# A change to a kernel

A Trainium2 kernel in raw Bass. Each change is traced through the code before it is run; then its result is given, and at the end why.

## The inputs

From the reference program:

~~~python
D_MODEL = 1024
BATCH = 1
SEQ = 512
DEPTH = 1
DEC_BATCH = 8
DEC_SEQ = 4
PAST_LEN = 1024
PAGE_SIZE = 128
EPS = 1e-6
NEG_INF = -1e30
FORCE_SCORE = 1e4
GDN_HEADS = 4
GDN_DK = 128
GDN_DV = 128
GDN_CONV = 4
GDN_CHUNK = 64
NSA_HEADS = 8
NSA_KV_HEADS = 2
NSA_HD = 64
NSA_GROUP = NSA_HEADS // NSA_KV_HEADS
CMP_BLOCK = 32
SEL_BLOCK = 64
SEL_TOPK = 16
WINDOW = 512
SEL_QBLOCK = 64
WIN_QBLOCK = 128
N_KV_STREAMS = 4
REL_BUCKETS = 32
REL_MAX_DIST = 2048
PEER_HEADS = 8
PEER_NKEYS = 128
PEER_EXPERTS = PEER_NKEYS * PEER_NKEYS
PEER_QDIM = 128
PEER_TOPK = 16
PEER_TBLOCK = 256
GDN_QK = GDN_HEADS * GDN_DK
GDN_V = GDN_HEADS * GDN_DV
GDN_CONV_CH = 2 * GDN_QK + GDN_V
NSA_Q = NSA_HEADS * NSA_HD
NSA_KV = NSA_KV_HEADS * NSA_HD
MIX_WIDTH = GDN_V + NSA_Q
OFF_CONV = 0
OFF_Z = OFF_CONV + GDN_CONV_CH
OFF_B = OFF_Z + GDN_V
OFF_A = OFF_B + GDN_HEADS
OFF_NQ = OFF_A + GDN_HEADS
OFF_NKV = OFF_NQ + NSA_Q
OFF_NWIN = OFF_NKV + N_KV_STREAMS * NSA_KV
~~~

The reference program's inputs, by name, type and shape:

~~~text
x_prompt: float32 [1, 512, 1024]
x_sample: float32 [8, 4, 1024]
cache_nsa_kv: float32 [1, 80, 128, 4, 2, 64]
page_table: int32 [8, 8]
state_win_kv: float32 [1, 8, 512, 2, 2, 64]
state_conv: float32 [1, 8, 3, 1536]
state_gdn: float32 [1, 8, 4, 128, 128]
norm1: float32 [1, 1024]
w_in: float32 [1, 1024, 3360]
gdn_conv_w: float32 [1, 4, 1536]
gdn_a_log: float32 [1, 4]
gdn_dt_bias: float32 [1, 4]
gdn_norm: float32 [1, 128]
nsa_q_norm: float32 [1, 64]
nsa_k_norm: float32 [1, 3, 64]
rel_bias: float32 [32, 8]
w_o: float32 [1, 1024, 1024]
norm2: float32 [1, 1024]
peer_wq: float32 [1, 1024, 1024]
peer_subkeys: float32 [1, 8, 2, 128, 64]
peer_u: float32 [1, 16384, 1024]
peer_v: float32 [1, 16384, 1024]
~~~

## The kernel

This version passes the check below. Parts that the changes do not touch are left out, as marked.

~~~python
from contextlib import ExitStack
import math
import numpy as np
import concourse.bass as bass
from concourse import mybir
F32 = mybir.dt.float32
BF16 = mybir.dt.bfloat16
U32 = mybir.dt.uint32
I32 = mybir.dt.int32
ALU = mybir.AluOpType
ACT = mybir.ActivationFunctionType
AX = mybir.AxisListType
P = 128
D_MODEL = 1024
KD = D_MODEL // P
SEQ = 512
DEC_BATCH = 8
DEC_SEQ = 4
NSAMP = DEC_BATCH * DEC_SEQ
TOK = SEQ + NSAMP
TILES = SEQ // P + 1
ROWS = [P] * (TILES - 1) + [NSAMP]
EPS = 1e-6
NEG = -1e30
GH = 4
CONV_CH = 1536
CT = CONV_CH // P
TAPS = 4
COLS = 1824
C_Z, C_B, C_A, C_NQ, C_KV, C_WIN, C_G = 0, 512, 516, 520, 1032, 1544, 1800
IN_DIM = CONV_CH + COLS
CP = TAPS - 1 + SEQ
CS = TAPS - 1 + DEC_SEQ
CW = CP + DEC_BATCH * CS
class Chain:
    def __init__(self, eng, sem):
        self.eng, self.sem, self.n = eng, sem, 0
    def __call__(self, ins):
        self.n += 1
        ins.then_inc(self.sem, 1)
        self.eng.wait_ge(self.sem, self.n)
class Shared:
    pass
class scope:
    def __init__(self, nc, ctx, tag, side="left", light=False):
        self.nc, self.ctx, self.tag, self.sems, self.side, self.light = nc, ctx, tag, [], side, light
        ctx.callback(self.close)
    def sb(self, name, shape, dtype=F32):
        return self.ctx.enter_context(self.nc.sbuf_tensor(f"{self.tag}_{name}", shape, dtype, side=self.side))
    def ps(self, name, shape, dtype=F32):
        return self.ctx.enter_context(self.nc.psum_tensor(f"{self.tag}_{name}", shape, dtype))
    def sem(self, name):
        self.sems.append(self.nc.alloc_semaphore(f"{self.tag}_{name}"))
        return self.sems[-1]
    def close(self):
        if self.sems:
            self.nc.clear_and_free_semaphores(self.sems)
            self.nc.all_engine_barrier(sem_only=self.light)
def project_stage(nc, I, O, S):
    with ExitStack() as ctx:
# ... lines 61 to 74 left out
        HALF = TOK // 2
# ... lines 76 to 85 left out
        def x_rows(m):
            return I["x_prompt"][0, m * P:(m + 1) * P, :] if m < TILES - 1 else \
                I["x_sample"].rearrange("b t d -> (b t) d")
        block = ctx.enter_context(nc.Block())
        @block.sync
        def _(sp):
            w = I["w_in"][0].rearrange("(k p) n -> p k n", p=P)
            for m in range(2, TILES):
                sp.wait_ge(xs_ok, m - 1)
                sp.dma_start(x[0:ROWS[m], m % 2, :], x_rows(m)).then_inc(x_in[m % 2], 16)
            for n in range(CT // 4):
                if n >= 2:
                    sp.wait_ge(mm_ok, len(jobs) - CT + 4 * (n - 1))
                sp.dma_start(w_conv[:, n % 2, :, :], w[:, :, 512 * n:512 * n + 512]).then_inc(wc_in[n % 2], 16)
        @block.gpsimd
        def _(pool):
            pool.memset(S.conv_in[:, :, 0:TAPS - 1], 0.0).then_inc(pad_ok, 1)
        @block.scalar
        def _(act):
            def normalise(m):
                r = ROWS[m]
                act.wait_ge(x_in[m % 2], 16 * (m // 2 + 1))
                if m >= 1:
                    act.wait_ge(sq_ok, m)
                act.activation(junk[0:r, :], x[0:r, m % 2, :], ACT.Square,
                               accum_out=sq[0:r, m:m + 1]).then_inc(sq_ok, 1)
                act.wait_ge(ms_ok, m + 1)
                act.activation(rt[0:r, m:m + 1], ms[0:r, m:m + 1], ACT.Sqrt).then_inc(root_ok, 1)
            normalise(0)
            for j, (kind, m, c) in enumerate(jobs):
                if kind == "t" and c == 0 and m + 1 < TILES:
                    normalise(m + 1)
                if j % 2 == 0:
                    act.wait_ge(mm_ok, j + 1)
                    if kind == "t":
                        n = min(512, COLS - c)
                        act.activation(S.h_tok[0:ROWS[m], m, c:c + n], acc[j % 4][0:ROWS[m], 0:n],
                                       ACT.Copy).then_inc(out_a, 1)
                    else:
                        act.activation(S.conv_in[:, c, TAPS - 1:TAPS - 1 + HALF], acc[j % 4][:, 0:HALF],
                                       ACT.Copy).then_inc(out_a, 1)
        @block.vector
        def _(dve):
# ... lines 129 to 165 left out
        def _(pe):
            def turn(m):
                r = ROWS[m]
                pe.wait_ge(xs_ok, m + 1)
                for g in range(2):
                    n = 2 * m + g
                    if n >= 2:
                        pe.wait_ge(tp_used, n - 1)
                    for k in range(4):
                        mm = pe.transpose(tp[n % 2][:, k, 0:r],
                                          xs[0:r, m % 2, (4 * g + k) * P:(4 * g + k + 1) * P],
                                          S.ident[0:r, 0:r])
                    mm.then_inc(tp_ok, 1)
            turn(0)
            for j, (kind, m, c) in enumerate(jobs):
                if kind == "t" and c == 512 and m + 1 < TILES:
                    turn(m + 1)
                if j >= 4:
                    pe.wait_ge(out_v if j % 2 else out_a, (j - 4) // 2 + 1)
                if kind == "t":
                    n = min(512, COLS - c)
# ... lines 187 to 206 left out
LEVELS = int(math.log2(P))
SAMPLE_LEVELS = int(math.log2(DEC_SEQ))
# ... lines 209 to 223 left out
        def _(sp):
            for m in range(2):
                sp.dma_start(S.x[:, m, :], I["x_prompt"][0, m * P:(m + 1) * P, :]).then_inc(S.x_in[m], 16)
            sp.dma_start(S.gain[:, :], I["norm1"].to_broadcast([P, D_MODEL])).then_inc(S.gain_in, 16)
            w = I["w_in"][0].rearrange("(k p) n -> p k n", p=P)
            for k in range(KD):
                sp.dma_start(S.w_tok[:, k, :], w[:, k, CONV_CH:IN_DIM]).then_inc(S.w_in[k], 16)
# ... lines 231 to 290 left out
def conv_stage(nc, I, O, S):
    TAIL = 3 + DEC_BATCH * 3
    W = CW - 3
# ... lines 294 to 311 left out
        def _(sp):
            sp.dma_start(rows28[0:TAPS, :], I["gdn_conv_w"][0]).then_inc(rows_in, 16)
            sp.dma_start(rows28[TAPS:, :], I["state_conv"][0].rearrange("b s c -> (b s) c"))\
                .then_inc(rows_in, 16)
            sp.wait_ge(tailr_ok, 3)
            sp.dma_start(O["conv_prompt"][0, 0], tail_r[0:3, :]).then_inc(stored, 16)
            sp.dma_start(O["conv_sample"][0].rearrange("b s c -> (b s) c"), tail_r[3:TAIL, :])\
                .then_inc(stored, 16)
            sp.wait_ge(stored, 32)
# ... lines 321 to 373 left out
            def silu(c):
                act.wait_ge(taps_ok, c + 1)
                act.activation(S.cs[:, c, 0:SEQ], tmp[:, c % 2, 0:SEQ], ACT.Silu).then_inc(silu_ok, 1)
                src = tmp[:, c % 2, CP:CW].rearrange("p (b s) -> p b s", s=CS)[:, :, 0:DEC_SEQ]
                act.activation(S.cs[:, c, SEQ:TOK].rearrange("p (b t) -> p b t", t=DEC_SEQ), src,
                               ACT.Silu).then_inc(silu_ok, 1)
# ... lines 380 to 390 left out
        def _(pool):
            for c in range(8):
                pool.wait_ge(silu_ok, 2 * (c + 1))
                pool.tensor_tensor(sqs[:, c, :], S.cs[:, c, :], S.cs[:, c, :], ALU.mult).then_inc(sq_ok, 1)
def delta_stage(nc, I, O, S):
    NP = TILES - 1
    SM = TILES - 1
    QS = P ** -0.5
    with ExitStack() as ctx:
# ... lines 400 to 410 left out
        LM = a.sb("LM", [P, 2, GH, P])
        Y = S.h_tok[:, 0:2, C_Z:C_Z + GH * P].rearrange("p x (h n) -> p x h n", h=GH)
# ... lines 413 to 419 left out
        LMJ = a.sb("lmj", [P, P], BF16)
# ... lines 421 to 439 left out
        before = [max([i for i in range(q) if items[i][1] == items[q][1]], default=None) if q else None
                  for q in range(len(items))]
        scan = list(range(NP)) + [SM]
        @block.sync
        def _(sp):
            sp.dma_start(gn[:, :], I["gdn_norm"].to_broadcast([P, P])).then_inc(small_in, 16)
            sp.dma_start(alog[:, :], I["gdn_a_log"].to_broadcast([P, GH])).then_inc(small_in, 16)
            sp.dma_start(dtb[:, :], I["gdn_dt_bias"].to_broadcast([P, GH])).then_inc(small_in, 16)
            sp.dma_start(s0[:, :, :, :], I["state_gdn"][0].rearrange("b h k v -> k b h v")).then_inc(s0_in, 16)
            sp.wait_ge(st_ok, NP * GH)
            sp.dma_start(O["gdn_prompt"][0, 0].rearrange("h k v -> k h v"), st[:, :, :]).then_inc(stored, 16)
            sp.wait_ge(sst_ok, GH * 2)
            sp.dma_start(O["gdn_sample"][0].rearrange("b h k v -> k b h v"), s0[:, :, :, :])\
                .then_inc(stored, 16)
            sp.wait_ge(stored, 32)
# ... lines 455 to 573 left out
        def _(act):
# ... lines 575 to 587 left out
            for m in range(TILES):
                r = ROWS[m]
                act.wait_ge(knT_mm, m + 1)
                act.activation(knT[:, m, :, 0:r], pb[6][:, :, 0:r], ACT.Copy).then_inc(knT_ok, 1)
                act.wait_ge(diff_ok, m + 1)
                for h in range(GH):
# ... lines 594 to 598 left out
            for q, (lv, m) in enumerate(items):
                r = ROWS[m]
                act.wait_ge(y_mm, q + 1)
                if q >= 2:
                    act.wait_ge(uy_mm, q - 1)
                act.activation(Y[0:r, q % 2, :, 0:r], pb[q % 2][0:r, :, 0:r], ACT.Copy).then_inc(y_sb, 1)
            for n, m in enumerate(scan):
                r = ROWS[m]
                act.wait_ge(vn_mm, n + 1)
                if n >= 2:
                    act.wait_ge(ds_mm, n - 1)
                act.activation(Y[0:r, n % 2, :, :], pb[2][0:r, :, :], ACT.Copy).then_inc(vn_sb, 1)
                act.wait_ge(o_ok, n + 1)
                for h in range(GH):
# ... lines 613 to 618 left out
            for m in range(TILES):
                r = ROWS[m]
                act.wait_ge(ogT_mm, m + 1)
                act.activation(S.mixT[:, 0:GH, m * P:m * P + r], pb[m % 2][:, :, 0:r], ACT.Copy).then_inc(og_out, 1)
        @block.gpsimd
        def _(pool):
# ... lines 625 to 646 left out
            for q, (lv, m) in enumerate(items):
# ... lines 648 to 654 left out
                pool.tensor_tensor(LM[0:r, q % 2, :, 0:r], L[0:r, m, :, 0:r], hb(S.join[0:r, lv, 0:r], r, r), ALU.mult)\
                    .then_inc(lm_ok, 1)
            pool.wait_ge(lm_ok, TILES + len(items))
            for m in range(TILES):
                r = ROWS[m]
# ... lines 660 to 677 left out
        def _(pe):
# ... lines 679 to 730 left out
            def y_product(q):
                lv, m = items[q]
                r = ROWS[m]
                pe.wait_ge(lm_ok, TILES + q + 1)
                pe.wait_ge(ut_ok, TILES if before[q] is None else TILES + before[q] + 1)
                if q >= 2:
                    pe.wait_ge(y_sb, q - 1)
                for h in range(GH):
                    mm = pe.matmul(pb[q % 2][0:r, h, 0:r], LM[0:r, q % 2, h, 0:r], U[0:r, m, h, 0:r],
                                   start=True, stop=True)
                mm.then_inc(y_mm, 1)
            y_product(0)
            for q, (lv, m) in enumerate(items):
# ... lines 744 to 755 left out
                mm.then_inc(uy_mm, 1)
            pe.wait_ge(ut_ok, TILES + len(items))
            pe.wait_ge(x_ok, 4)
            pe.wait_ge(kd_ok, TILES)
# ... lines 760 to 812 left out
NH = 8
HD = 64
GROUPS = 2
PH = NH // GROUPS
NB = SEQ // 32
REL_BUCKETS = 32
PAST = 1024
D_MAX = PAST + DEC_SEQ - 1
TABLE = D_MAX + P
WIN = 512
WTABLE = WIN + DEC_SEQ - 1
SCALE = HD ** -0.5
NK = PAST // P
CB = PAST // 32
PAGES = PAST // P
SEQS = 4
FLOOR = -1e29
def bucket_starts():
    d = np.arange(D_MAX + 1)
    exact = REL_BUCKETS // 2
    df = np.maximum(d, 1).astype(np.float32)
    far = exact + (np.log(df / np.float32(exact)) / np.float32(math.log(2048 / exact))
                   * np.float32(REL_BUCKETS - exact)).astype(np.int32)
    b = np.where(d < exact, d, np.minimum(far, REL_BUCKETS - 1))
    return [int(x) for x in np.searchsorted(b, np.arange(b[-1] + 2))]
def keys_stage(nc, I, O, S, scratch):
    NG = 18
    W = NG * HD
    with ExitStack() as ctx:
# ... lines 842 to 868 left out
        def dram(t, offset, dims):
            return bass.AP(t.tensor, offset, dims)
# ... lines 871 to 945 left out
            def keep_kT(m):
                dve.wait_ge(kT_mm, m + 1)
                dve.tensor_copy(S.kT[:, :, m * P:m * P + ROWS[m]], pk[m % 2][:, 0:2, 0:ROWS[m]]).then_inc(kT_ok, 1)
# ... lines 949 to 989 left out
        def _(act):
# ... lines 991 to 1004 left out
            for m in range(TILES):
                r = ROWS[m]
                act.wait_ge(qT_mm, m + 1)
                act.activation(S.qT[:, :, m * P:m * P + r], pT[m % 2][:, :, 0:r], ACT.Copy).then_inc(qT_ok, 1)
            for h in range(0, NH, 2):
                act.wait_ge(back_mm, h + 1)
                act.activation(S.bias[:, h, :], pb[0][:, :], ACT.Copy).then_inc(back_a, 1)
        @block.gpsimd
        def _(pool):
# ... lines 1014 to 1026 left out
        def _(pe):
# ... lines 1028 to 1048 left out
            for h in range(NH):
                if h >= 2:
                    pe.wait_ge(back_v if h % 2 else back_a, h // 2)
                pe.matmul(pb[h % 2][:, :], turn[:, :], back[:, h, :], start=True, stop=True).then_inc(back_mm, 1)
def load_windows(sp, I, S, bb, b):
    sp.dma_start(S.win[:, b, :, :], I["state_win_kv"][0, SEQS * bb + b].rearrange(
        "(k p) s g d -> p k (s g d)", p=P)).then_inc(S.win_in[b], 16)
def gather_pages(pool, I, S, bb, b):
    cache = I["cache_nsa_kv"][0].rearrange("n p s g d -> (n p) (s g d)")
    for n in range(PAGES):
        c = (SEQS * bb + b) * PAGES + n
        pool.indirect_dma_start(S.pages[:, b, n, :], None, cache,
                                bass.IndirectOffsetOnAxis(S.page_row[:, c:c + 1], 0)).then_inc(S.page_in[b], 16)
def attend_prompt_stage(nc, I, O, S):
    NQ = TILES - 1
    with ExitStack() as ctx:
# ... lines 1065 to 1085 left out
        V_COL = (C_KV + 3 * P, C_WIN + P)
# ... lines 1087 to 1091 left out
        def _(sp):
            sp.dma_start(table[:, :], I["page_table"].rearrange("b n -> (b n)").unsqueeze(0)
                         .to_broadcast([P, DEC_BATCH * PAGES])).then_inc(table_in, 16)
            for b in range(SEQS):
                load_windows(sp, I, S, 0, b)
        @block.gpsimd
        def _(pool):
            pool.iota(row[:, :], [[0, 1]], base=0, channel_multiplier=1).then_inc(row_ok, 1)
            pool.wait_ge(page_row_ok, 1)
            for b in range(SEQS):
                gather_pages(pool, I, S, 0, b)
        @block.tensor
        def _(pe):
            def scores(i):
                qt, h = items[i]
                g, j = h // PH, h % PH
                rows, nk = slice(g * HD, (g + 1) * HD), (qt + 1) * P
                for br in range(2):
                    if i >= 1:
                        pe.wait_ge(lg_ok, 2 * (i - 1) + br + 1)
                    pe.matmul(p_s[br][:, 0:nk], S.qT[rows, j, qt * P:(qt + 1) * P], S.kT[rows, br, 0:nk],
                              start=True, stop=True).then_inc(s_mm, 1)
            def turn(i):
                qt, h = items[i]
                for br in range(2):
                    pe.wait_ge(e_ok, 2 * i + br + 1)
                    if i >= 1:
                        pe.wait_ge(t_ok, 2 * (i - 1) + br + 1)
                    for kt in range(qt + 1):
                        mm = pe.transpose(p_t[br][:, kt, :], lg[:, i % 2, br, kt * P:(kt + 1) * P], S.ident[:, :])
                    mm.then_inc(t_mm, 1)
            def values(i):
                qt, h = items[i]
                g = h // PH
                if h == 0 and qt >= 1:
                    pe.wait_ge(o_ok, qt)
                for br in range(2):
                    pe.wait_ge(t_ok, 2 * i + br + 1)
                    for kt in range(qt + 1):
                        c = V_COL[br] + g * HD
                        mm = pe.matmul(p_o[br][:, h, :], pt[:, i % 2, br, kt, :], S.h_tok[:, kt, c:c + HD],
                                       start=(kt == 0), stop=(kt == qt))
                mm.then_inc(pv_mm, 1)
# ... lines 1135 to 1148 left out
            def to_mix(qt):
                pe.wait_ge(o_ok, qt + 1)
                o = oc[:, 0, :, :].rearrange("p h d -> p (h d)")
                for j in range(4):
                    mm = pe.transpose(p_c[:, j, :], o[:, j * P:(j + 1) * P], S.ident[:, :])
                mm.then_inc(oT_mm, 1)
            n = len(items)
            compressed(0)
            for i in range(n + 2):
# ... lines 1158 to 1161 left out
                if 1 <= i <= n:
                    turn(i - 1)
                if i >= 2 and items[i - 2][1] == NH - 1:
                    to_mix(items[i - 2][0])
                    if i < n:
                        compressed(items[i][0])
        @block.vector
        def _(dve):
# ... lines 1170 to 1177 left out
            def compressed(qt):
                nb = 4 * (qt + 1)
                dve.wait_ge(c_mm, qt + 1)
                sc = p_c[:, 0, :].rearrange("p (h n) -> p h n", h=NH)[:, :, 0:nb]
                y0 = SEQ - P - qt * P + 31
                l = lc[:, :, 0:nb]
                step(dve.tensor_tensor(l, sc, S.bias[:, :, y0:y0 + 32 * (nb - 1) + 1:32], ALU.add))
                step(dve.tensor_reduce(mc[:, :], l, AX.X, ALU.max))
                step(dve.tensor_scalar(mc[:, :], mc[:, :], FLOOR, None, ALU.max))
                dve.tensor_tensor(l, l, mc[:, :].unsqueeze(2).to_broadcast([P, NH, nb]), ALU.subtract).then_inc(c_lg, 1)
                dve.wait_ge(c_e, qt + 1)
                dve.tensor_reduce(sm[:, qt, 2, :], l, AX.X, ALU.add).then_inc(c_ok, 1)
            def logits(i):
                qt, h = items[i]
                nk = (qt + 1) * P
                for br in range(2):
                    dve.wait_ge(s_mm, 2 * i + br + 1)
                    if i >= 2:
                        dve.wait_ge(t_mm, 2 * (i - 2) + br + 1)
                    dve.tensor_tensor_reduce(lg[:, i % 2, br, 0:nk], p_s[br][:, 0:nk], S.bias[:, h, SEQ - nk:SEQ],
                                             1.0, FLOOR, ALU.add, ALU.max, mx[:, qt, h, br:br + 1]).then_inc(lg_ok, 1)
                dve.wait_ge(lg_ok, 2 * i + 2)
                dve.tensor_scalar(nm[:, qt, h, :], mx[:, qt, h, :], -1.0, None, ALU.mult).then_inc(nm_ok, 1)
            def copy_turned(i):
                qt, h = items[i]
                dve.wait_ge(t_mm, 2 * i + 2)
                if i >= 2:
                    dve.wait_ge(pv_mm, i - 1)
                dve.wait_ge(t_ok, 2 * i + 1)
                dve.tensor_copy(pt[:, i % 2, 1, 0:qt + 1, :], p_t[1][:, 0:qt + 1, :]).then_inc(t_ok, 1)
            def combine(qt):
# ... lines 1209 to 1223 left out
                dve.tensor_tensor(oc[:, 0, :, :], oc[:, 0, :, :], oc[:, 2, :, :], ALU.add).then_inc(o_ok, 1)
            n = len(items)
            compressed(0)
            for i in range(n + 2):
                if i < n:
                    logits(i)
                if i >= 2 and items[i - 2][1] == NH - 1:
                    combine(items[i - 2][0])
                if 1 <= i <= n:
                    copy_turned(i - 1)
                if 2 <= i < n and items[i - 2][1] == NH - 1:
                    compressed(items[i][0])
        @block.scalar
        def _(act):
            def compressed(qt):
                nb = 4 * (qt + 1)
                l = lc[:, :, 0:nb]
                act.wait_ge(c_lg, qt + 1)
                act.activation(l, l, ACT.Exp).then_inc(c_e, 1)
                act.wait_ge(ct_mm, qt + 1)
                act.activation(pct[:, :], p_c[:, 1, :], ACT.Copy).then_inc(ct_ok, 1)
            def exps(i):
                qt, h = items[i]
                nk = (qt + 1) * P
                act.wait_ge(nm_ok, i + 1)
                for br in range(2):
                    act.activation(lg[:, i % 2, br, 0:nk], lg[:, i % 2, br, 0:nk], ACT.Exp,
                                   bias=nm[:, qt, h, br:br + 1], accum_out=sm[:, qt, br, h:h + 1]).then_inc(e_ok, 1)
            def copy_turned(i):
                qt, h = items[i]
                act.wait_ge(t_mm, 2 * i + 1)
                if i >= 1:
                    act.wait_ge(t_ok, 2 * i)
                if i >= 2:
                    act.wait_ge(pv_mm, i - 1)
                act.activation(pt[:, i % 2, 0, 0:qt + 1, :], p_t[0][:, 0:qt + 1, :], ACT.Copy).then_inc(t_ok, 1)
            def to_mix(qt):
                act.wait_ge(oT_mm, qt + 1)
                act.activation(S.mixT[:, GH:KD, qt * P:(qt + 1) * P], p_c[:, :, :], ACT.Copy).then_inc(oT_ok, 1)
            n = len(items)
            compressed(0)
            for i in range(n + 2):
                if i < n:
                    exps(i)
                if 1 <= i <= n:
                    copy_turned(i - 1)
                if i >= 2 and items[i - 2][1] == NH - 1:
                    to_mix(items[i - 2][0])
                    if i < n:
                        compressed(items[i][0])
def attend_sample_stage(nc, I, O, S):
    NEW = NSAMP
    NQB = SEQS
    VS, VC = 3 * P, P
    A_USES, D_USES = 2 * NQB + 3, 2 * NQB + 2
    LO, HI = 1, 15
    with ExitStack() as ctx:
# ... lines 1281 to 1310 left out
        def new_v(c):
            return S.h_tok[0:NEW, TILES - 1, c:c + P]
        @block.sync
        def _(sp):
            for b in range(NQB):
                sp.wait_ge(win_in[b], 16)
                sp.wait_ge(pv_mm, b + 1)
                load_windows(sp, I, S, 1, b)
        @block.gpsimd
        def _(pool):
            for b in range(NQB):
                pool.wait_ge(page_in[b], 16 * PAGES)
                pool.wait_ge(pv_mm, b + 1)
                gather_pages(pool, I, S, 1, b)
# ... lines 1325 to 1353 left out
            def scores(bb, b):
                i = NQB * bb + b
                q = S.qbd[:, i, :, :, :].rearrange("p g j t -> p (g j t)")
                rows = slice(32 * b, 32 * b + 32)
                pe.wait_ge(a_ok, A_USES * bb + 2 * b + 2)
                pe.wait_ge(d_ok, D_USES * bb + 2 * b + 2)
                for h in range(2):
                    pe.matmul(p_s[h][rows, :], q, kT[:, b % 2, 512 * h:512 * h + 512], start=True, stop=True)
                pe.matmul(p_w[rows, :], q, kwT[:, b % 2, :], start=True, stop=True)
                mm = pe.matmul(p_n[rows, 2, :], q, kc[:, b % 2, :], start=True, stop=True)
                mm.then_inc(s_mm, 1)
# ... lines 1365 to 1484 left out
        def _(act):
            for bb in range(2):
                for b in range(NQB):
# ... lines 1488 to 1491 left out
                    act.activation(kT[:, b % 2, 0:512].rearrange("p (n c) -> p n c", c=P), p_t[0][:, :, :],
                                   ACT.Copy).then_inc(a_ok, 1)
                    act.wait_ge(a_mm, ua + 2)
                    act.activation(kwT[:, b % 2, :].rearrange("p (n c) -> p n c", c=P), p_t[0][:, :, :],
                                   ACT.Copy).then_inc(a_ok, 1)
                act.wait_ge(c_lg, bb + 1)
                act.activation(lc[:, :], lc[:, :], ACT.Exp, bias=nm[:, 0:1], accum_out=sm[:, 0:1]).then_inc(c_e, 1)
# ... lines 1499 to 1502 left out
                act.wait_ge(a_mm, ua + 1)
                act.activation(pts[:, 0:4, :], p_t[0][:, :, :], ACT.Copy).then_inc(a_ok, 1)
                act.wait_ge(a_mm, ua + 2)
                act.activation(ptw[:, :, :], p_t[0][:, :, :], ACT.Copy).then_inc(a_ok, 1)
                act.wait_ge(a_mm, ua + 3)
                c0 = SEQ + NQB * DEC_SEQ * bb
                for par in range(2):
                    rows = slice(par * HD, (par + 1) * HD)
                    src = p_t[0][rows, 0, :].rearrange("p (b j q t) -> p q j b t", b=NQB, j=4, q=2, t=DEC_SEQ)
                    last = act.activation(S.mixT[rows, GH:KD, c0:c0 + NQB * DEC_SEQ].rearrange(
                        "p j (b t) -> p j b t", t=DEC_SEQ), src[:, par], ACT.Copy)
                last.then_inc(a_ok, 1)
PEERS = 8
KEYS = 128
TOPK = 16
PICKS = PEERS * TOPK
FAR = -3e38
BATCH = 16
UNITS = SEQ + NSAMP
QUADRANTS = P // NSAMP
U_SLOTS, V_SLOTS, D_SLOTS = 8, 6, 4
W_LAG, D_LAG, C_LAG, Y_LAG = 2, 19, 20, 24
class Experts:
    def __init__(self, nc, ctx, I, O, S):
        self.I, self.O, self.S = I, O, S
        a = scope(nc, ctx, "ex", side="right", light=True)
        self.u = a.sb("u", [P, U_SLOTS, D_MODEL])
        self.v = a.sb("v", [P, V_SLOTS, D_MODEL])
        self.xn = a.sb("xn", [P, 2, D_MODEL])
        self.hres = a.sb("hres", [P, 3, D_MODEL])
        self.pick = a.sb("pick", [P, 2, PICKS], U32)
        self.gate = a.sb("gate", [P, 2, PICKS])
        self.diag = a.sb("diag", [P, D_SLOTS, P])
        self.spread = a.sb("spread", [P, NSAMP])
        self.dots, self.ge, self.w = (a.sb(n, [P, 2, BATCH]) for n in ("dots", "ge", "w"))
        self.keys = a.sb("keys", [P, PEERS, 2, KEYS])
        self.gain = a.sb("gain", [P, D_MODEL])
        self.out = a.ps("out", [P, 2, 512])
        self.u_in = [a.sem(f"u_in{i}") for i in range(U_SLOTS)]
        self.v_in = [a.sem(f"v_in{i}") for i in range(V_SLOTS)]
        self.ready, self.spread_in, self.spread_ok = (a.sem(n) for n in ("ready", "spread_in", "spread_ok"))
        self.dot_ok, self.ge_ok, self.w_ok, self.diag_ok, self.v_used, self.y_ok = (a.sem(n) for n in (
            "dot_ok", "ge_ok", "w_ok", "diag_ok", "v_used", "y_ok"))
        self.y_out = [a.sem(f"y_out{i}") for i in range(3)]
        self.n_pool = self.n_dve = self.n_act = self.n_pe = 0
        self.n_u = self.n_v = 0
    def tile(self, n):
        m = min(n // P, TILES - 1)
        return m, n - m * P
    def last(self, m):
        return UNITS if m == TILES - 1 else (m + 1) * P
    def picked(self, eng, n):
        m, k = self.tile(n)
        if k == 0:
            eng.wait_ge(self.ready, m + 1)
            if m == TILES - 1:
                eng.wait_ge(self.spread_in, 16 * (3 * QUADRANTS - 1))
    def pool(self, pool, upto):
        for n in range(self.n_pool, upto):
            while self.n_u < min(n + 1 + U_SLOTS, UNITS):
                j = self.n_u
                m, k = self.tile(j)
                self.picked(pool, j)
                if j >= U_SLOTS:
                    pool.wait_ge(self.dot_ok, j - U_SLOTS + 1)
                pool.indirect_dma_start(self.u[:, j % U_SLOTS, :], None, self.I["peer_u"][0],
                                        bass.IndirectOffsetOnAxis(self.pick[:, m % 2, k:k + 1], 0))\
                    .then_inc(self.u_in[j % U_SLOTS], 16)
                self.n_u += 1
            while self.n_v < min(n + 1 - C_LAG + V_SLOTS, UNITS):
                j = self.n_v
                m, k = self.tile(j)
                if j >= V_SLOTS:
                    pool.wait_ge(self.v_used, j - V_SLOTS + 1)
                pool.indirect_dma_start(self.v[:, j % V_SLOTS, :], None, self.I["peer_v"][0],
                                        bass.IndirectOffsetOnAxis(self.pick[:, m % 2, k:k + 1], 0))\
                    .then_inc(self.v_in[j % V_SLOTS], 16)
                self.n_v += 1
        self.n_pool = max(upto, self.n_pool)
    def dve(self, dve, upto):
        for n in range(self.n_dve, upto):
            if n < UNITS:
                m, k = self.tile(n)
                self.picked(dve, n)
                s = n % U_SLOTS
                dve.wait_ge(self.u_in[s], 16 * (n // U_SLOTS + 1))
                if n % BATCH == 0 and n >= 2 * BATCH:
                    dve.wait_ge(self.ge_ok, n // BATCH - 1)
                at = n % BATCH
                dve.tensor_tensor_reduce(self.u[:, s, :], self.u[:, s, :], self.xn[:, m % 2, :], 1.0, 0.0,
                                         ALU.mult, ALU.add, self.dots[:, n // BATCH % 2, at:at + 1])\
                    .then_inc(self.dot_ok, 1)
            b = (n - W_LAG) // BATCH - 1
            if b >= 0 and (n - W_LAG) % BATCH == 0 and b * BATCH < UNITS:
                m, k = self.tile(b * BATCH)
                dve.wait_ge(self.ge_ok, b + 1)
                if b >= 2:
                    dve.wait_ge(self.diag_ok, BATCH * (b - 1))
                dve.tensor_tensor(self.w[:, b % 2, :], self.ge[:, b % 2, :], self.gate[:, m % 2, k:k + BATCH],
                                  ALU.mult).then_inc(self.w_ok, 1)
            for m in range(TILES):
                if n == self.last(m) - 1 + Y_LAG:
                    r = ROWS[m]
                    dve.wait_ge(self.v_used, self.last(m))
                    dve.tensor_tensor(self.hres[0:r, m % 3, :], self.out[0:r, :, :].rearrange("p a b -> p (a b)"),
                                      self.hres[0:r, m % 3, :], ALU.add).then_inc(self.y_ok, 1)
        self.n_dve = max(upto, self.n_dve)
    def act(self, act, upto):
        for n in range(self.n_act, upto):
            b = n // BATCH
            if n < UNITS and n % BATCH == BATCH - 1:
                act.wait_ge(self.dot_ok, BATCH * (b + 1))
                if b >= 2:
                    act.wait_ge(self.w_ok, b - 1)
                act.activation(self.ge[:, b % 2, :], self.dots[:, b % 2, :], ACT.Gelu).then_inc(self.ge_ok, 1)
            j = n - D_LAG
            if 0 <= j < UNITS:
                m, k = self.tile(j)
                if j % BATCH == 0:
                    act.wait_ge(self.w_ok, j // BATCH + 1)
                if j == 0:
                    act.wait_ge(self.spread_ok, 1)
                if j >= D_SLOTS:
                    act.wait_ge(self.v_used, j - D_SLOTS + 1)
                r = ROWS[m]
                shape = self.S.ident[:, :] if m < TILES - 1 else self.spread[:, :]
                act.activation(self.diag[:, j % D_SLOTS, 0:r], shape, ACT.Copy,
                               scale=self.w[:, j // BATCH % 2, j % BATCH:j % BATCH + 1]).then_inc(self.diag_ok, 1)
        self.n_act = max(upto, self.n_act)
    def pe(self, pe, upto):
        for n in range(self.n_pe, upto):
            j = n - C_LAG
            if 0 <= j < UNITS:
                m, k = self.tile(j)
                r, s = ROWS[m], j % V_SLOTS
                pe.wait_ge(self.diag_ok, j + 1)
                pe.wait_ge(self.v_in[s], 16 * (j // V_SLOTS + 1))
                if k == 0 and m >= 1:
                    pe.wait_ge(self.y_ok, m)
                for half in range(2):
                    mm = pe.matmul(self.out[0:r, half, :], self.diag[:, j % D_SLOTS, 0:r],
                                   self.v[:, s, half * 512:half * 512 + 512], start=(k == 0),
                                   stop=(j == self.last(m) - 1))
                mm.then_inc(self.v_used, 1)
        self.n_pe = max(upto, self.n_pe)
    def store(self, sp, m):
        dst = self.O["y_prompt"][0, m * P:(m + 1) * P, :] if m < TILES - 1 else \
            self.O["y_sample"].rearrange("b t d -> (b t) d")
        sp.wait_ge(self.y_ok, m + 1)
        sp.dma_start(dst, self.hres[0:ROWS[m], m % 3, :]).then_inc(self.y_out[m % 3], 16)
    def stored(self, sp, m):
        sp.wait_ge(self.y_out[m % 3], 16 * (m // 3 + 1))
ENDS = [P * (m + 1) for m in range(TILES - 1)] + [UNITS + Y_LAG]
def route_stage(nc, I, O, S, ex, m, n0, n1):
    r, par = ROWS[m], m % 2
    sample = m == TILES - 1
    at = lambda share: n0 + int(share * (n1 - n0))
    with ExitStack() as ctx:
        a = scope(nc, ctx, f"r{m}", light=True)
        w_o = a.sb("w", [P, KD, D_MODEL])
        wq = ex.u if m == 0 else w_o
        xnT = a.sb("xnT", [P, KD, P])
        qT = a.sb("qT", [P, PEERS, P])
# ... lines 1666 to 1673 left out
        pos = a.sb("pos", [P, PEERS, TOPK], U32)
        half = a.sb("half", [P, 2, PEERS, TOPK], U32)
        halff = a.sb("halff", [P, 2, PEERS, TOPK])
        eid = a.sb("eid", [P, 2, PEERS, TOPK])
        sq, ms, rt, rstd, tot = (a.sb(n, [P, k]) for n, k in (
            ("sq", 1), ("ms", 1), ("rt", 1), ("rstd", 1), ("tot", PEERS)))
        if sample:
            gate_s, pick_s = a.sb("gate_s", [NSAMP, PICKS]), a.sb("pick_s", [NSAMP, PICKS], U32)
            gate, pick = gate_s[:, :], pick_s[:, :]
        else:
            gate, pick = ex.gate[:, par, :], ex.pick[:, par, :]
        gate = gate.rearrange("p (h k) -> p h k", h=PEERS)
        hres, xn = ex.hres[0:r, m % 3, :], ex.xn[0:r, par, :]
        acc = [a.ps(f"acc{i}", [P, 512]) for i in range(2)]
        psc = [acc[i][:, :].rearrange("p (h n) -> p h n", n=KEYS) for i in range(2)]
# ... lines 1689 to 1700 left out
        def _(sp):
# ... lines 1702 to 1704 left out
            if m >= 3:
                ex.store(sp, m - 3)
                ex.stored(sp, m - 3)
            sp.dma_start(hres, I["x_prompt"][0, m * P:(m + 1) * P, :] if not sample else
                         I["x_sample"].rearrange("b t d -> (b t) d")).then_inc(x_in, 16)
            if m == 0:
                sp.dma_start(ex.gain[:, :], I["norm2"].to_broadcast([P, D_MODEL])).then_inc(gain_in, 16)
                sp.dma_start(sub.rearrange("n h (c d) -> n h c d", c=2),
                             I["peer_subkeys"][0].rearrange("h c n d -> n h c d")).then_inc(sub_in, 16)
            else:
                sp.wait_ge(mm_ok, 1)
            w = I["peer_wq"][0].rearrange("(k p) n -> p k n", p=P)
# ... lines 1717 to 1728 left out
        def _(pe):
# ... lines 1730 to 1735 left out
            for part in range(2):
                for k in range(KD):
                    if part == 0 and k % 2 == 0:
                        pe.wait_ge(w_in[k // 2], 16)
                    mm = pe.matmul(acc[part][0:r, :], S.mixT[:, k, m * P:m * P + r],
# ... lines 1741 to 1753 left out
            for g in range(2):
                for h in range(4):
                    for k in range(KD):
                        if h == 0 and g == 0 and k % 2 == 0:
                            pe.wait_ge(wq_in[k // 2], 16)
                        c = (4 * g + h) * P
# ... lines 1760 to 1777 left out
        def _(dve):
# ... lines 1779 to 1792 left out
            for part in range(2):
                c = slice(part * 512, part * 512 + 512)
                last = dve.tensor_tensor(hres[:, c], acc[part][0:r, :], hres[:, c], ALU.add)
            last.then_inc(h_ok, 1)
            dve.wait_ge(sq_ok, 1)
# ... lines 1798 to 1801 left out
            if m == 0:
                dve.wait_ge(gain_in, 16)
            dve.scalar_tensor_tensor(out=xn, in0=hres, scalar=rstd[0:r, 0:1], in1=ex.gain[0:r, :],
                                     op0=ALU.mult, op1=ALU.mult).then_inc(xn_ok, 1)
            ex.dve(dve, at(0.2))
# ... lines 1807 to 1809 left out
            def best(vals, n, src, places, since, until):
                share = lambda i: at(since + (until - since) * i / 5)
                for i0, lo in ((0, 0), (3, 8)):
                    for i in range(n):
                        last = dve.max(vals(i)[:, lo:lo + 8], src(i))
                    step(last)
                    ex.dve(dve, share(i0 + 1))
                    for i in range(n):
                        last = dve.max_index(places(i)[:, lo:lo + 8], vals(i)[:, lo:lo + 8], src(i))
                    step(last)
                    ex.dve(dve, share(i0 + 2))
                    if lo == 0:
                        for i in range(n):
                            last = dve.match_replace(src(i), vals(i)[:, 0:8], src(i), FAR)
                        step(last)
                        ex.dve(dve, share(i0 + 3))
            dve.wait_ge(sc_ok, 4)
            best(lambda i: val[0:r, i, :], 2 * PEERS, lambda i: sc[0:r, i, :], lambda i: where[0:r, i, :], 0.4, 0.65)
            f = where[0:r, :, :].rearrange("p (h c) k -> p h c k", c=2)
            dve.tensor_scalar(wf[0:r, 0, :, :], f[:, :, 0, :], float(KEYS), None, ALU.mult)
            dve.tensor_copy(wf[0:r, 1, :, :], f[:, :, 1, :])
            v = val[0:r, :, :].rearrange("p (h c) k -> p h c k", c=2)
            shape = [r, PEERS, TOPK, TOPK]
            step(dve.tensor_tensor(cand[0:r, :, :, :], v[:, :, 0, :].unsqueeze(3).to_broadcast(shape),
                                   v[:, :, 1, :].unsqueeze(2).to_broadcast(shape), ALU.add))
            best(lambda h: top[0:r, h, :], PEERS, lambda h: cand[0:r, h, :, :].rearrange("p a b -> p (a b)"),
                 lambda h: pos[0:r, h, :], 0.65, 0.8)
            if m >= 2:
                dve.wait_ge(ex.v_used, ex.last(m - 2))
            step(dve.tensor_tensor(gate, top[0:r, :, :], top[0:r, :, 0:1].to_broadcast([r, PEERS, TOPK]), ALU.subtract))
            dve.sem_inc(top_ok, 1)
            step(dve.tensor_scalar(half[0:r, 0, :, :], pos[0:r, :, :], 4, None, ALU.logical_shift_right))
            step(dve.tensor_scalar(half[0:r, 1, :, :], pos[0:r, :, :], TOPK - 1, None, ALU.bitwise_and))
            step(dve.tensor_copy(halff[0:r, :, :, :], half[0:r, :, :, :]))
            for c in range(2):
                step(dve.tensor_tensor(cand[0:r], halff[0:r, c, :, :].unsqueeze(3).to_broadcast(shape),
                                       S.index16[0:r, :].unsqueeze(1).unsqueeze(1).to_broadcast(shape), ALU.is_equal))
                step(dve.tensor_tensor(cand[0:r], cand[0:r], wf[0:r, c, :, :].unsqueeze(2).to_broadcast(shape), ALU.mult))
                step(dve.tensor_reduce(eid[0:r, c, :, :], cand[0:r], AX.X, ALU.add))
                ex.dve(dve, at(0.85 + 0.05 * c))
            dve.wait_ge(exp_ok, 1)
            step(dve.tensor_reduce(tot[0:r, :], gate, AX.X, ALU.add))
            step(dve.reciprocal(tot[0:r, :], tot[0:r, :]))
            step(dve.tensor_tensor(gate, gate, tot[0:r, :].unsqueeze(2).to_broadcast([r, PEERS, TOPK]), ALU.mult))
# ... lines 1854 to 1857 left out
        def _(act):
            ex.act(act, at(0.1))
            act.wait_ge(h_ok, 1)
            act.activation(big[0:r, 0:D_MODEL], hres, ACT.Square, accum_out=sq[0:r, :]).then_inc(sq_ok, 1)
            act.wait_ge(ms_ok, 1)
            act.activation(rt[0:r, :], ms[0:r, :], ACT.Sqrt).then_inc(root_ok, 1)
            ex.act(act, at(0.2))
            act.wait_ge(tp_mm, 1)
            act.activation(xnT[:, 0:4, 0:r], tp[0][:, :, 0:r], ACT.Copy).then_inc(tp_a, 1)
            ex.act(act, at(0.3))
            for g in range(2):
                act.wait_ge(q_mm, g + 1)
                act.activation(qT[:, 4 * g:4 * g + 4, 0:r], pq[g][:, :, 0:r], ACT.Copy).then_inc(q_ok, 1)
                ex.act(act, at(0.35 + 0.05 * g))
            for n in range(4):
                act.wait_ge(sc_mm, n + 1)
                act.activation(sc[0:r, 4 * n:4 * n + 4, :], psc[n % 2][0:r, :, :], ACT.Copy).then_inc(sc_ok, 1)
            ex.act(act, at(0.8))
            act.wait_ge(top_ok, 1)
# ... lines 1877 to 1879 left out
        def _(pool):
            ex.pool(pool, n1)
# ... lines 1882 to 1885 left out
        def _(sp):
            for m in range(TILES - 3, TILES):
                ex.store(sp, m)
            for m in range(TILES - 3, TILES):
                ex.stored(sp, m)
        @block.gpsimd
        def _(pool):
            ex.pool(pool, ENDS[-1])
        @block.vector
        def _(dve):
            ex.dve(dve, ENDS[-1])
        @block.scalar
        def _(act):
            ex.act(act, ENDS[-1])
        @block.tensor
        def _(pe):
            ex.pe(pe, ENDS[-1])
def shared_constants(nc, ctx, S):
    a = scope(nc, ctx, "sc")
    S.ident = a.sb("ident", [P, P])
    S.index16 = a.sb("index16", [P, TOPK])
# ... lines 1907 to 1922 left out
def shared_weights(nc, ctx, S):
    a = scope(nc, ctx, "sw")
    S.x, S.gain = a.sb("x", [P, 2, D_MODEL]), a.sb("gain", [P, D_MODEL])
    S.x_in, S.gain_in = [a.sem(f"x_in{i}") for i in range(2)], a.sem("gain_in")
    S.w_tok = a.sb("w_tok", [P, KD, COLS])
    S.w_in = [a.sem(f"w_in{k}") for k in range(KD)]
def shared_delta(nc, ctx, S):
    a = scope(nc, ctx, "sg")
    S.cs = a.sb("cs", [P, CT, TOK])
    S.zs = a.sb("zs", [P, TILES, 512])
    S.nrm = a.sb("nrm", [P, TILES, 8])
# ... lines 1934 to 1946 left out
def shared_pages(nc, ctx, S):
    a = scope(nc, ctx, "sp")
    S.pages = a.sb("pages", [P, SEQS, PAGES, 4 * P])
    S.win = S.conv_in[:, :, :].rearrange("p c w -> p (c w)")[:, 0:SEQS * 4 * 2 * P]\
        .rearrange("p (b k c) -> p b k c", b=SEQS, k=4)
    S.page_in = [a.sem(f"page_in{i}") for i in range(SEQS)]
    S.win_in = [a.sem(f"win_in{i}") for i in range(SEQS)]
def scratch_tensors(nc):
    return {n: nc.dram_tensor(f"scratch_{n}", s, d, kind="Internal").ap() for n, s, d in (
        ("tab", [4, NH, TABLE], F32), ("tabw", [4, NH, WTABLE], F32), ("gates", [DEC_SEQ, DEC_BATCH, 24], F32))}
def mix(nc, ctx, S):
    S.mixT = scope(nc, ctx, "mx").sb("mixT", [P, KD, TOK])
def decoder_step(nc, x_prompt, x_sample, cache_nsa_kv, page_table, state_win_kv, state_conv, state_gdn,
# ... lines 1960 to 1963 left out
    I = dict(x_prompt=x_prompt, x_sample=x_sample, cache_nsa_kv=cache_nsa_kv, page_table=page_table,
# ... lines 1965 to 1968 left out
    O = dict(y_prompt=y_prompt, y_sample=y_sample, kv_rows_prompt=kv_rows_prompt, win_prompt=win_prompt,
             conv_prompt=conv_prompt, gdn_prompt=gdn_prompt, kv_rows_sample=kv_rows_sample,
             win_sample=win_sample, conv_sample=conv_sample, gdn_sample=gdn_sample)
    S = Shared()
# ... lines 1973 to 1997 left out
_INS = ['x_prompt', 'x_sample', 'cache_nsa_kv', 'page_table', 'state_win_kv', 'state_conv', 'state_gdn',
        'norm1', 'w_in', 'gdn_conv_w', 'gdn_a_log', 'gdn_dt_bias', 'gdn_norm', 'nsa_q_norm', 'nsa_k_norm',
        'rel_bias', 'w_o', 'norm2', 'peer_wq', 'peer_subkeys', 'peer_u', 'peer_v']
_OUTS = [((1, SEQ, D_MODEL), 'float32'), ((DEC_BATCH, DEC_SEQ, D_MODEL), 'float32'),
# ... lines 2002 to 2005 left out
def kernel(**inputs):
# ... lines 2007 to 2012 left out
    for name in _INS:
        a = _np.ascontiguousarray(inputs[name])
        arrays[f"in_{name}_dram"] = a
        args.append(nc.dram_tensor(f"in_{name}_dram", a.shape, _mybir.dt.from_np(a.dtype), kind="ExternalInput").ap())
    for i, (shape, dtype) in enumerate(_OUTS):
        dt = _mybir.dt.from_np(_np.dtype(dtype))
        args.append(nc.dram_tensor(f"out_{i}_dram", shape, dt, kind="ExternalOutput").ap())
    decoder_step(nc, *args)
    r = _run(nc, [arrays], core_ids=[0])
    return tuple(r.results[0][f"out_{i}_dram"] for i in range(len(_OUTS)))
~~~

## The check

Each version is built for the chip and then run in the instruction-level simulator with its race detector on. The run must end, and the outputs must be finite and agree with the reference within bounds. A version can fail by a data race, a semaphore race, a deadlock, NaN or inf, wrong values, a read of memory that it has not written, or a refusal by the build. The simulator fills memory that was never written with NaN and refuses most reads of bytes that still belong to an earlier tile.

## Change 1, to the kernel above

~~~diff
--- before.py
+++ after.py
@@ -1521,7 +1521,8 @@
 UNITS = SEQ + NSAMP
 QUADRANTS = P // NSAMP
 U_SLOTS, V_SLOTS, D_SLOTS = 8, 6, 4
-W_LAG, D_LAG, C_LAG, Y_LAG = 2, 19, 20, 24
+W_LAG, D_LAG, C_LAG, A_LAG, Y_LAG = 2, 19, 20, 21, 24
+D_TAKES, D_OF = 2, 2
 class Experts:
     def __init__(self, nc, ctx, I, O, S):
         self.I, self.O, self.S = I, O, S
@@ -1543,14 +1544,26 @@
         self.ready, self.spread_in, self.spread_ok = (a.sem(n) for n in ("ready", "spread_in", "spread_ok"))
         self.dot_ok, self.ge_ok, self.w_ok, self.diag_ok, self.v_used, self.y_ok = (a.sem(n) for n in (
             "dot_ok", "ge_ok", "w_ok", "diag_ok", "v_used", "y_ok"))
+        self.v_added = a.sem("v_added")
         self.y_out = [a.sem(f"y_out{i}") for i in range(3)]
         self.n_pool = self.n_dve = self.n_act = self.n_pe = 0
         self.n_u = self.n_v = 0
     def tile(self, n):
         m = min(n // P, TILES - 1)
         return m, n - m * P
+    def on_dve(self, j):
+        m, k = self.tile(j)
+        return m < TILES - 1 and k % D_OF < D_TAKES
+    def wait_used(self, eng, j):
+        n = sum(self.on_dve(i) for i in range(j + 1))
+        if self.on_dve(j):
+            eng.wait_ge(self.v_added, n)
+        else:
+            eng.wait_ge(self.v_used, j + 1 - n)
     def last(self, m):
         return UNITS if m == TILES - 1 else (m + 1) * P
+    def size(self, m):
+        return ROWS[m]
     def picked(self, eng, n):
         m, k = self.tile(n)
         if k == 0:
@@ -1573,7 +1586,7 @@
                 j = self.n_v
                 m, k = self.tile(j)
                 if j >= V_SLOTS:
-                    pool.wait_ge(self.v_used, j - V_SLOTS + 1)
+                    self.wait_used(pool, j - V_SLOTS)
                 pool.indirect_dma_start(self.v[:, j % V_SLOTS, :], None, self.I["peer_v"][0],
                                         bass.IndirectOffsetOnAxis(self.pick[:, m % 2, k:k + 1], 0))\
                     .then_inc(self.v_in[j % V_SLOTS], 16)
@@ -1596,14 +1609,34 @@
             if b >= 0 and (n - W_LAG) % BATCH == 0 and b * BATCH < UNITS:
                 m, k = self.tile(b * BATCH)
                 dve.wait_ge(self.ge_ok, b + 1)
-                if b >= 2:
-                    dve.wait_ge(self.diag_ok, BATCH * (b - 1))
+                made = sum(not self.on_dve(i) for i in range(BATCH * (b - 1)))
+                if made:
+                    dve.wait_ge(self.diag_ok, made)
                 dve.tensor_tensor(self.w[:, b % 2, :], self.ge[:, b % 2, :], self.gate[:, m % 2, k:k + BATCH],
                                   ALU.mult).then_inc(self.w_ok, 1)
+            j = n - A_LAG
+            if 0 <= j < UNITS and self.on_dve(j):
+                m, k = self.tile(j)
+                s, i = j % V_SLOTS, sum(self.on_dve(i) for i in range(j))
+                dve.wait_ge(self.v_in[s], 16 * (j // V_SLOTS + 1))
+                dve.wait_ge(self.w_ok, j // BATCH + 1)
+                if i:
+                    dve.wait_ge(self.v_added, i)
+                dve.scalar_tensor_tensor(out=self.hres[:, m % 3, :], in0=self.v[:, s, :],
+                                         scalar=self.w[:, j // BATCH % 2, j % BATCH:j % BATCH + 1],
+                                         in1=self.hres[:, m % 3, :], op0=ALU.mult, op1=ALU.add)\
+                    .then_inc(self.v_added, 1)
             for m in range(TILES):
                 if n == self.last(m) - 1 + Y_LAG:
                     r = ROWS[m]
-                    dve.wait_ge(self.v_used, self.last(m))
+                    ours = [j for j in range(self.last(m)) if not self.on_dve(j)]
+                    adds = self.last(m) - len(ours)
+                    if adds:
+                        dve.wait_ge(self.v_added, adds)
+                    if not ours or self.tile(ours[-1])[0] < m:
+                        dve.sem_inc(self.y_ok, 1)
+                        continue
+                    dve.wait_ge(self.v_used, len(ours))
                     dve.tensor_tensor(self.hres[0:r, m % 3, :], self.out[0:r, :, :].rearrange("p a b -> p (a b)"),
                                       self.hres[0:r, m % 3, :], ALU.add).then_inc(self.y_ok, 1)
         self.n_dve = max(upto, self.n_dve)
@@ -1616,33 +1649,35 @@
                     act.wait_ge(self.w_ok, b - 1)
                 act.activation(self.ge[:, b % 2, :], self.dots[:, b % 2, :], ACT.Gelu).then_inc(self.ge_ok, 1)
             j = n - D_LAG
-            if 0 <= j < UNITS:
+            if 0 <= j < UNITS and not self.on_dve(j):
                 m, k = self.tile(j)
-                if j % BATCH == 0:
-                    act.wait_ge(self.w_ok, j // BATCH + 1)
-                if j == 0:
+                i = sum(not self.on_dve(i) for i in range(j))
+                act.wait_ge(self.w_ok, j // BATCH + 1)
+                if i == 0:
                     act.wait_ge(self.spread_ok, 1)
-                if j >= D_SLOTS:
-                    act.wait_ge(self.v_used, j - D_SLOTS + 1)
+                if i >= D_SLOTS:
+                    act.wait_ge(self.v_used, i - D_SLOTS + 1)
                 r = ROWS[m]
                 shape = self.S.ident[:, :] if m < TILES - 1 else self.spread[:, :]
-                act.activation(self.diag[:, j % D_SLOTS, 0:r], shape, ACT.Copy,
+                act.activation(self.diag[:, i % D_SLOTS, 0:r], shape, ACT.Copy,
                                scale=self.w[:, j // BATCH % 2, j % BATCH:j % BATCH + 1]).then_inc(self.diag_ok, 1)
         self.n_act = max(upto, self.n_act)
     def pe(self, pe, upto):
         for n in range(self.n_pe, upto):
             j = n - C_LAG
-            if 0 <= j < UNITS:
+            if 0 <= j < UNITS and not self.on_dve(j):
                 m, k = self.tile(j)
+                ours = [i for i in range(self.last(m) - self.size(m), self.last(m)) if not self.on_dve(i)]
                 r, s = ROWS[m], j % V_SLOTS
-                pe.wait_ge(self.diag_ok, j + 1)
+                i = sum(not self.on_dve(i) for i in range(j))
+                pe.wait_ge(self.diag_ok, i + 1)
                 pe.wait_ge(self.v_in[s], 16 * (j // V_SLOTS + 1))
-                if k == 0 and m >= 1:
+                if j == ours[0] and m >= 1:
                     pe.wait_ge(self.y_ok, m)
                 for half in range(2):
-                    mm = pe.matmul(self.out[0:r, half, :], self.diag[:, j % D_SLOTS, 0:r],
-                                   self.v[:, s, half * 512:half * 512 + 512], start=(k == 0),
-                                   stop=(j == self.last(m) - 1))
+                    mm = pe.matmul(self.out[0:r, half, :], self.diag[:, i % D_SLOTS, 0:r],
+                                   self.v[:, s, half * 512:half * 512 + 512], start=(j == ours[0]),
+                                   stop=(j == ours[-1]))
                 mm.then_inc(self.v_used, 1)
         self.n_pe = max(upto, self.n_pe)
     def store(self, sp, m):
@@ -1835,7 +1870,8 @@
             best(lambda h: top[0:r, h, :], PEERS, lambda h: cand[0:r, h, :, :].rearrange("p a b -> p (a b)"),
                  lambda h: pos[0:r, h, :], 0.65, 0.8)
             if m >= 2:
-                dve.wait_ge(ex.v_used, ex.last(m - 2))
+                ex.wait_used(dve, ex.last(m - 2) - 1)
+                ex.wait_used(dve, ex.last(m - 2) - 2)
             step(dve.tensor_tensor(gate, top[0:r, :, :], top[0:r, :, 0:1].to_broadcast([r, PEERS, TOPK]), ALU.subtract))
             dve.sem_inc(top_ok, 1)
             step(dve.tensor_scalar(half[0:r, 0, :, :], pos[0:r, :, :], 4, None, ALU.logical_shift_right))
~~~

### Trace

1. The hunks, in order.
- Constants: adds `A_LAG` = 21, `D_TAKES, D_OF = 2, 2`.
- `Experts.__init__`: one new semaphore, `v_added`. New methods `on_dve`, `wait_used`, `size`.
- `pool`: the wait for a free `v` slot goes through `wait_used`.
- `dve`: the wait before `w` is rewritten, an accumulate of `w*v` into `hres[:, m % 3, :]` is added, and the tile-end code signals `y_ok` either alone or after the PSUM add.
- `act` and `pe`: units taken by the vector engine are skipped, `diag` slots are numbered by `i`, and `start`/`stop` follow `ours`.
- `route_stage`: the wait before `gate` is overwritten becomes two `wait_used` calls on the vector queue.

2. Which units move. `k % D_OF < D_TAKES` is `k % 2 < 2`, always true, so `on_dve` is true for all of m = 0..3, that is j = 0..511. Units 512..543 (the sample tile) stay on ScalarE and TensorE. `wait_used(eng, j)` for j ≤ 511 therefore waits `v_added >= j + 1`; for j ≥ 512 it waits `v_used >= j - 511`.

3. Legality and value of the new accumulate. `in0` is `v[:, s, :]` [128, 1024] in SBUF, `in1` and `out` are `hres[:, m % 3, :]`, and the scalar is a [128, 1] fp32 column of `w`. All start at partition 0, so the Trainium skill's VectorE rule on two SBUF inputs in different quadrants is kept. For a prompt tile the former matmul with diag(w) gives w[p]·v[p], and adding that to the residual is the same sum. `hres` of tile m was written in stage m, and `h_ok`, then `sq_ok`, order that write before `xn`. The adds begin in the next stage. The value is right.

4. Is the chain of adds safe on one engine? The Trainium skill says that the drain between VectorE instructions does not make a read-after-write safe. The line `if i: dve.wait_ge(self.v_added, i)` waits for every earlier add, and `w_ok >= j // BATCH + 1` covers the scalar. For j = 0, `w` of batch 0 is issued at n = 18 and the add at n = 21. Both are ordered by waits.

5. Reuse of `w`. Batch b is written at n = 16b + 18. Adds issued before then reach j = 16b − 4, and that add itself waited for all earlier ones. The last reader of the same slot, batch b−2, is j = 16b − 17, so it has completed. `made` is 0 throughout: for b = 33 it counts `range(512)`, all on the vector engine. No reader from ScalarE is lost, since ScalarE reads only batches 32 and 33, and no batch follows in those slots.

6. Tile end. For m = 0..3, `ours` is empty, so the queue waits `v_added >= 128*(m+1)` and then runs `sem_inc(self.y_ok, 1)`. At n = last − 1 + 24, adds through last − 1 have already been issued, so that count can be met. For m = 4, `adds` = 512 and `v_used` = 32. TensorE's wait `y_ok >= 4` at j = 512 has its four increments, and `start` is set at j = 512. The store in stage 3 of tile 0 waits `y_ok >= 1`, signalled at n = 151. These close.

7. `diag` slots. For sample units i = 0..31, `diag_ok` counts i + 1 and the wait `v_used >= i - 3` frees a slot. `i == 0` takes `spread_ok`. The counters agree.

8. The `gate` wait. For m = 2 it needs `v_added >= 128`, issued by this same queue. The call `decoder_step` that gives n0 and n1 is left out. `ENDS` is 128, 256, 384, 512, 568, and since a tile's units need its picks, the stage after tile m's routing ends at `ENDS[m]`. Stage 2 is then 128..256. The second `best` ends with `ex.dve(dve, at(0.8))` = 230, so adds through j = 208 precede the wait. For m = 4 it is 486, adds through 464, against 384. The self-wait is met.

9. Does Pool still get its slots within a stage? The bound is `while self.n_v < min(n + 1 - C_LAG + V_SLOTS, UNITS)`, that is n_v < n − 13, so iteration n issues up to j = n − 14. Its wait is `self.wait_used(pool, j - V_SLOTS)`, for unit n − 20. Mid-stage, n = 60: v[46] waits for unit 40, `v_added >= 41`. The vector engine adds 40 at its iteration 61. That iteration needs u[61], which Pool issued at n = 53, and v[40], issued at n = 54. There is no cycle in mid-stage, but Pool iteration n needs vector iteration n + 1.

10. The last trip of a stage. `route_stage` has `ex.pool(pool, n1)`. With n1 = 128, Pool's last iteration is n = 127 and issues v[113], waiting for unit 107, `v_added >= 108`. The vector engine run up to n1 ends at n = 127, where `j = n - A_LAG` = 106. It has then posted 107 increments. One is missing. Before the change, TensorE with `C_LAG` = 20 reached j = 107 at n = 127, which gave the exact 108 that `v_used` needed. The shift to 21 without a matching term in Pool's bound breaks this.

11. Could the vector engine run on into the next stage and supply it? `route_stage` opens `scope(nc, ctx, f"r{m}", light=True)`. Its `close` clears the scope's semaphores and calls `self.nc.all_engine_barrier(sem_only=self.light)`, so no engine enters the next stage until Pool finishes. Could it run beyond n1 inside the stage? The final vector lines of `route_stage` are left out. Every printed share is at most `at(0.9)`, and `at` tops out at n1. Add 107 belongs to iteration n = 128, whose `picked` belongs to the next tile, and next-stage calls resume from `n_dve`. On the printed bounds the 108th increment falls behind the barrier.

12. Is there some other supplier of `v_added`? Its only `then_inc` is the new add. Pool cannot skip the wait: j = 113 is ≥ `V_SLOTS`. So Pool stands at `v_added >= 108` and the other engines stand at the stage's end.

13. Verdict. The values, the reuse of `w`, `hres` and `diag`, and the `gate` wait all hold up. The certain fault is the off-by-one between Pool's prefetch bound and the vector lag at the end of the first stage with expert work. It does not depend on the schedule. The forecast is a deadlock in the route stage of tile 1, with Pool waiting for a count that the vector engine would reach only after the barrier. The remaining doubt is the unseen end of the vector block and the unseen n0 and n1.

Verdict before the run: it deadlocks (chance of passing: 6 in 100).

### Result

The version deadlocked.

~~~text
DeadlockException: Deadlock detected!
simulate(): machine quiescent with 5 timeline(s) still parked — deadlock:
  Core 0: DVE waits for PL, PL waits for DVE.
  Core 0: DVE is stuck at I-8185 (EventSemaphore): barrier_Pool_Activation_PE_DVE_SP_release (Sem97) is 0 and must be >= 1. PL I-8189 (EventSemaphore, just before kernel.py:57) would add 4, but comes 4 instructions after I-8169, where PL is stuck; 9 more instructions would add to it.
  Core 0: PL is stuck at I-8169 (RegisterMove, just before kernel.py:1590): ex_v_added (Sem123) is 107 and must be >= 108. DVE I-8340 (TensorScalarPtr, kernel.py:1625) would add 1, but comes 8 instructions after I-8185, where DVE is stuck; 404 more instructions would add to it.
  Core 0: SP is stuck at I-8187 (EventSemaphore): barrier_Pool_Activation_PE_DVE_SP_release (Sem97) is 0 and must be >= 1. PL I-8189 (EventSemaphore, just before kernel.py:57) would add 4, but comes 4 instructions after I-8169, where PL is stuck; 9 more instructions would add to it.
  Core 0: ACT is stuck at I-8181 (EventSemaphore): barrier_Pool_Activation_PE_DVE_SP_release (Sem97) is 0 and must be >= 1. PL I-8189 (EventSemaphore, just before kernel.py:57) would add 4, but comes 4 instructions after I-8169, where PL is stuck; 9 more instructions would add to it.
  Core 0: PE is stuck at I-8183 (EventSemaphore): barrier_Pool_Activation_PE_DVE_SP_release (Sem97) is 0 and must be >= 1. PL I-8189 (EventSemaphore, just before kernel.py:57) would add 4, but comes 4 instructions after I-8169, where PL is stuck; 9 more instructions would add to it.
~~~

## Trying a fix

Step 10 found this fault. The Pool line shows it: `ex_v_added` is 107 and must be >= 108, while DVE, which supplies the next add, stands at the barrier. Pool's printed `v` bound has to use `A_LAG`, the greater lag.

~~~diff
--- before.py
+++ after.py
@@ -1583,5 +1583,5 @@
                     .then_inc(self.u_in[j % U_SLOTS], 16)
                 self.n_u += 1
-            while self.n_v < min(n + 1 - C_LAG + V_SLOTS, UNITS):
+            while self.n_v < min(n + 1 - A_LAG + V_SLOTS, UNITS):
                 j = self.n_v
                 m, k = self.tile(j)
~~~

At n = 127 Pool now stops at v[112], whose wait is `v_added >= 107`; the vector queue posts exactly 107. Later stage ends shift by 128 alike, and n = 567 still covers all 544 units. The vector iteration 126 now needs a gather behind Pool's u[128] and its `ready` wait, but printed shares stop at 115. The left-out stage end and the never-run sample handover leave some doubt. Chance of passing: 88 in 100.

The patched version passed the check.

The run confirms that Pool's last `v` gather of a stage no longer waits for an add behind the barrier, and that the sample handover completes; no chip ran it. The patch cures the fault and keeps every prompt unit on the vector engine. It gives up one trip of lead for each `v` gather, sample units included, though TensorE still takes those at `C_LAG`. The forecast's worry about `ready` at iteration 126 rested partly on left-out lines.

## Why change 1 failed

The rule that decides the case is in the code: a wait that stands before a barrier needs an increment issued before that barrier. Before the change TensorE's lag in `pe` and Pool's bound both used `C_LAG`, so they ended a stage together. A chip would hang too, since the wait can never be satisfied; the Trainium skill's page on debugging hangs lists unsatisfiable semaphore waits as a cause.

The trace in hindsight. Steps 10 and 11 decided it. The message settles the doubt about the omitted end of the vector block: whatever stands there, it issues no further add before the barrier.

Step 5's "Adds issued before then reach j = 16b − 4" is false for b = 33, since unit 524 is a sample unit and the vector engine's adds end at 511. There the last reader of the slot is add 511, which no later add waits for. What covers it is the tile-end wait of tile 3, `v_added >= 512`, which the vector queue passes at n = 535, before it writes `w` for batch 33 at n = 546. The step's conclusion stands.

Step 8 rested on inferred stage bounds. Its waits, and the sample handover of steps 6 and 7, lay beyond the deadlock, and the patched version ran through them.

To carry over. When work moves to another engine with a different lag, recompute at each stage's last trip whether every count another engine waits for before the barrier is issued by then.
